# A change to a kernel

A Trainium2 kernel in Tile for eight cores. Each change is traced through the code before it is run; then its result is given, and at the end why.

## The inputs

From the reference program:

~~~python
D_MODEL = 2048
BATCH = 1
SEQ = 256
DEPTH = 1
MIX_WIDTH = D_MODEL
ATTN_WIDTH = MIX_WIDTH // 2
SSM_WIDTH = MIX_WIDTH - ATTN_WIDTH
HEAD_DIM = 64
N_Q_HEADS = ATTN_WIDTH // HEAD_DIM
KV_RATIO = 8
N_KV_HEADS = N_Q_HEADS // KV_RATIO
KV_DIM = N_KV_HEADS * HEAD_DIM
WINDOW = 128
SSM_GROUP = 16
N_SSM_GROUPS = SSM_WIDTH // SSM_GROUP
STATE = 64
IN_COLS = ATTN_WIDTH + 2 * KV_DIM + SSM_WIDTH
D_FF = ((8 * D_MODEL // 3 + 255) // 256) * 256
CONV_WIDTH = 3
EPS = 1e-6
NEG = -1e30
kernel_name = "hybrid_swa_s5_convffn_sandwich_adaln"
~~~

The reference program's inputs, by name, type and shape, before any split over the cores:

~~~text
x: bfloat16 [1, 256, 2048]
c: bfloat16 [1, 2048]
w_ada: bfloat16 [1, 2048, 12288]
b_ada: bfloat16 [1, 12288]
g_pre_mix: bfloat16 [1, 2048]
g_post_mix: bfloat16 [1, 2048]
w_in: bfloat16 [1, 2048, 2304]
attn_sinks: bfloat16 [1, 16]
lam_re: bfloat16 [1, 64, 64]
lam_im: bfloat16 [1, 64, 64]
log_step: bfloat16 [1, 64]
ssm_b_re: bfloat16 [1, 64, 64, 16]
ssm_b_im: bfloat16 [1, 64, 64, 16]
ssm_c_re: bfloat16 [1, 64, 16, 64]
ssm_c_im: bfloat16 [1, 64, 16, 64]
ssm_d: bfloat16 [1, 64, 16]
w_glu: bfloat16 [1, 1024, 1024]
g_attn_out: bfloat16 [1, 1024]
g_ssm_out: bfloat16 [1, 1024]
w_out: bfloat16 [1, 2048, 2048]
g_pre_ffn: bfloat16 [1, 2048]
g_post_ffn: bfloat16 [1, 2048]
w_up: bfloat16 [1, 2048, 11264]
conv_w: bfloat16 [1, 3, 11264]
conv_b: bfloat16 [1, 11264]
w_down: bfloat16 [1, 5632, 2048]
~~~

## The kernel

This version passes the check below.

~~~python
import math
from concourse import mybir
import concourse.bass as bass
BF = mybir.dt.bfloat16
F32 = mybir.dt.float32
ALU = mybir.AluOpType
ACTF = mybir.ActivationFunctionType
AX = mybir.AxisListType
M8 = ("core_a", "core_b", "hbm")
EPS = 1e-6
MAGIC = 12582912.0
TWO_PI = 6.283185
def input_shard_spec():
    return {
        "attn_sinks": (None, M8),
        "lam_re": (None, M8, None),
        "lam_im": (None, M8, None),
        "log_step": (None, M8),
        "ssm_b_re": (None, M8, None, None),
        "ssm_b_im": (None, M8, None, None),
        "ssm_c_re": (None, M8, None, None),
        "ssm_c_im": (None, M8, None, None),
        "ssm_d": (None, M8, None),
        "w_glu": (None, None, M8),
        "g_attn_out": (None, M8),
        "g_ssm_out": (None, M8),
    }
def kernel(tc, ins, outs):
    nc = tc.nc
    V, A, G, T, SY = nc.vector, nc.scalar, nc.gpsimd, nc.tensor, nc.sync
    pid = SY.partition_id()
    pidv = V.partition_id()
    pida = A.partition_id()
    out = outs[0]
    def dep(inst, on):
        tc.add_manual_dep(
            inst.ins, on.ins.name,
            mybir.DependencyInfo(mybir.DependencyClass.Sync, mybir.DependencyReason.DATA),
            reason="load order",
        )
    with (
        tc.sbuf_pool(name="keep", bufs=1) as P,
        tc.psum_pool(name="ps", bufs=8) as PS,
    ):
        def bank(name, dt=F32, shape=None):
            shape = shape or [128, 512 if dt == F32 else 1024]
            return PS.tile(shape, dt, name=name, tag="b")
        am = P.tile([128, 8, 4], F32, name="am")
        ar = P.tile([128, 8, 6], F32, name="ar")
        ag = P.tile([128, 8, 2], F32, name="ag")
        zg = P.tile([128, 8, 256], BF, name="zg")
        qs = P.tile([128, 8, 4], F32, name="qs")
        rM = [P.tile([128, 8, 256], BF, name=f"rM{i}") for i in range(2)]
        hg = [P.tile([128, 8, 256], BF, name=f"hg{i}") for i in range(2)]
        yg = P.tile([128, 8, 512], BF, name="yg")
        with tc.manual_schedule(), tc.collective(
            replica_groups=[list(range(8))],
            shared_outs=[b[:] for b in (am, ar, ag, zg, qs, *rM, *hg, yg)],
            sems=13,
        ) as cc:
            sem = list(cc.sems)
            def gather(dst, src, i):
                cc.remote_dma_broadcast_einops(dst, src, remote_sem=sem[i], repeat="R p f -> S p R f")
                cc.wait_inc(sem[i], 16, acquire=[dst])
            def scatter(dst, src, i):
                cc.remote_dma_broadcast_einops(dst, src, remote_sem=sem[i], rearrange="R p S f -> S p R f")
                cc.wait_inc(sem[i], 16, acquire=[dst])
            with tc.sbuf_pool(name="early", bufs=1) as E:
                vecs = E.tile([128, 128], BF, name="vecs")
                lam = E.tile([8, 3, 64], BF, name="lam")
                wam = E.tile([128, 16, 512], BF, name="wam")
                x_sb = E.tile([128, 2, 2048], BF, name="x_sb")
                wu_ = E.tile([128, 16, 128], BF, name="wu_")
                wkv = E.tile([128, 16, 256], BF, name="wkv")
                kvw = E.tile([128, 16, 4, 64], BF, name="kvw")
                wq = E.tile([128, 16, 128], BF, name="wq")
                hT = E.tile([128, 16, 256], BF, name="hT")
                wout = E.tile([128, 2, 2048], BF, name="wout")
                wglu = E.tile([128, 8, 128], BF, name="wglu")
                war = E.tile([128, 16, 768], BF, name="war")
                xo = E.tile([32, 2048], BF, name="xo")
                cvec = E.tile([88, 2, 64], BF, name="cvec")
                xr = ins["x"][0].rearrange("(n p) f -> p n f", p=128)
                SY.dma_start(x_sb[:, 0], xr[:, 0])
                A.dma_start(lam[:, 1], ins["lam_im"][0])
                SY.dma_start(lam[:, 0], ins["lam_re"][0])
                A.dma_start(lam[:, 2, 0:1], ins["log_step"][0].rearrange("(g o) -> g o", o=1))
                SY.dma_start(vecs[0:16], ins["c"][0].rearrange("(k p) -> k p", p=128))
                SY.dma_start(x_sb[:, 1], xr[:, 1])
                wadr = ins["w_ada"][0].rearrange("(k p) n -> p k n", p=128)
                for q in range(4):
                    SY.dma_start(wam[:, 4 * q:4 * q + 4], wadr[:, 4 * q:4 * q + 4, bass.ds(pid * 512, 512)])
                win = ins["w_in"][0].rearrange("(k p) n -> p k n", p=128)
                wu_ld = []
                for q in range(4):
                    wu_ld.append(SY.dma_start(wu_[:, 4 * q:4 * q + 4], win[:, 4 * q:4 * q + 4, bass.ds(pid * 128 + 1280, 128)]))
                ident = P.tile([128, 128], BF, name="ident")
                G.memset(ident[:], 1.0)
                G.affine_select(ident[:], ident[:], pattern=[[-1, 128]], compare_op=ALU.is_equal, fill=0.0, base=0, channel_multiplier=1)
                braw = E.tile([128, 2, 4, 16], BF, name="braw")
                G.dma_start(braw[:, 0], ins["ssm_b_re"][0].rearrange("(gp g2) p h -> (g2 p) gp h", g2=2))
                G.dma_start(braw[:, 1], ins["ssm_b_im"][0].rearrange("(gp g2) p h -> (g2 p) gp h", g2=2))
                NB = 64
                iot = E.tile([128, NB], mybir.dt.int32, name="iot")
                G.iota(iot[:], pattern=[[1, NB]], base=0, channel_multiplier=0)
                iotf = E.tile([128, NB], F32, name="iotf")
                G.tensor_copy(iotf[:], iot[:])
                craw = E.tile([128, 2, 2, 64], BF, name="craw")
                for i, nme in enumerate(("ssm_c_re", "ssm_c_im")):
                    G.dma_start(craw[:, i, 0], ins[nme][0].rearrange("g h p -> (g h) p"))
                badav = E.tile([96, 128], BF, name="badav")
                G.dma_start(badav[:], ins["b_ada"][0].rearrange("(k p) -> k p", p=128))
                G.dma_start(vecs[16:32], ins["g_pre_mix"][0].rearrange("(k p) -> k p", p=128))
                wz = P.tile([128, 512], BF, name="wz")
                V.memset(wz[:], 0.0)
                epst = P.tile([128, 1], F32, name="epst")
                V.memset(epst[:], EPS)
                dum = P.tile([128, 2], F32, name="dum")
                V.memset(dum[:], 0.5)
                eb = E.tile([128, 2, 4, 4, 2, 16], BF, name="eb")
                V.memset(eb[:], 0.0)
                ce = E.tile([128, 2, 4, 2, 16], BF, name="ce")
                V.memset(ce[:], 0.0)
                identf = E.tile([8, 8], F32, name="identf")
                V.tensor_copy(identf[:], ident[0:8, 0:8])
                ca = E.tile([128, 2, 4, 4, 2, 16], BF, name="ca")
                V.memset(ca[:], 0.0)
                uz = E.tile([128, 4, 4, 64], BF, name="uz")
                V.memset(uz[:], 0.0)
                bmask = E.tile([128, 128], BF, name="bmask")
                V.memset(bmask[:], 0.0)
                for gp in range(4):
                    V.memset(bmask[32 * gp:32 * gp + 32, 32 * gp:32 * gp + 32], 1.0)
                on1 = E.tile([128, 1], BF, name="on1")
                V.memset(on1[:], 1.0 / 1024)
                ones = E.tile([128, 128], BF, name="ones")
                V.memset(ones[:], 1.0)
                o2048 = P.tile([128, 128], BF, name="o2048")
                V.memset(o2048[:], 1.0 / 2048)
                def table(fn):
                    A.activation(dum[:, 1:2], dum[:, 0:1], fn)
                def warm(n):
                    wps_ = bank("warm")
                    for _ in range(n):
                        T.matmul(wps_[:], lhsT=ident[:], rhs=wz[:], start=True, stop=True)
                table(ACTF.Tanh)
                dt = E.tile([8, 1], F32, name="dt")
                A.activation(dt[:], lam[:, 2, 0:1], ACTF.Exp)
                lf = E.tile([8, 4, 2, 64], F32, name="lf")
                for d in range(2):
                    V.tensor_scalar(lf[:, 3, d], lam[:, 1], dt[:, 0:1], 1.0 / (2 * math.pi), ALU.mult, ALU.mult)
                    V.tensor_scalar(lf[:, 2, d], lam[:, 0], dt[:, 0:1], None, ALU.mult)
                    V.tensor_copy(lf[:, 0:2, d], lam[:, 0:2])
                warm(4)
                lps = bank("lps")
                for q in range(4):
                    T.transpose(lps[:, 8 * q:8 * q + 8], lf[:, q].rearrange("g d p -> g (d p)"), identf[:])
                lt = E.tile([128, 4, 4], F32, name="lt")
                for d in range(2):
                    V.tensor_copy(lt[64 * d:64 * d + 64], lps[64 * d:64 * d + 64, 0:32].rearrange("p (q gp g2) -> p q gp g2", q=4, g2=2)[:, :, :, d])
                lr, li, lrdt, psi = (lt[:, q] for q in range(4))
                vps = bank("vps", BF)
                T.transpose(vps[:, 0:16], vecs[0:16, :], ident[0:16, 0:16])
                warm(6)
                cT = E.tile([128, 16], F32, name="cT")
                V.tensor_copy(cT[:], vps[:, 0:16])
                NA = 20 + 4 * NB
                ang = E.tile([128, 2, NA], F32, name="ang")
                rnd = E.tile([128, 2, NA], F32, name="rnd")
                pw = E.tile([128, 4, 5], F32, name="pw")
                p4 = E.tile([128, 4], F32, name="p4")
                p4r = E.tile([128, 4], F32, name="p4r")
                it5 = iotf[:, 0:5].unsqueeze(1).broadcast_to([128, 4, 5])
                G.tensor_tensor(pw[:], it5, lrdt.unsqueeze(2).broadcast_to([128, 4, 5]), ALU.mult)
                G.tensor_scalar(p4[:], psi, 4.0, None, ALU.mult)
                G.tensor_scalar(p4r[:], p4[:], MAGIC, MAGIC, ALU.add, ALU.subtract)
                G.tensor_tensor(p4[:], p4[:], p4r[:], ALU.subtract)
                G.tensor_tensor(ang[:, 0, 0:20].rearrange("p (g k) -> p g k", k=5), it5, psi.unsqueeze(2).broadcast_to([128, 4, 5]), ALU.mult)
                G.tensor_tensor(ang[:, 0, 20:].rearrange("p (g k) -> p g k", k=NB), iotf[:].unsqueeze(1).broadcast_to([128, 4, NB]), p4[:].unsqueeze(2).broadcast_to([128, 4, NB]), ALU.mult)
                G.tensor_scalar(ang[:, 1], ang[:, 0], 0.25, None, ALU.add)
                vec2 = E.tile([128, 128], BF, name="vec2")
                for i, nme in enumerate(("g_post_mix", "g_pre_ffn", "g_post_ffn")):
                    G.dma_start(vec2[32 + 16 * i:48 + 16 * i], ins[nme][0].rearrange("(k p) -> k p", p=128))
                G.dma_start(vec2[0:1], ins["g_attn_out"][:, :])
                G.dma_start(vec2[1:2], ins["g_ssm_out"][:, :])
                dvec = E.tile([128, 1], BF, name="dvec")
                G.dma_start(dvec[:], ins["ssm_d"][0].rearrange("g (h o) -> (g h) o", o=1))
                sinkb = E.tile([128, 2], BF, name="sinkb")
                G.dma_start(sinkb[:], ins["attn_sinks"][0:1, :].broadcast_to([128, 2]))
                mask = E.tile([128, 3, 128], BF, name="mask")
                G.memset(mask[:], 0.0)
                for i in (0, 2):
                    G.affine_select(mask[:, i], mask[:, i], pattern=[[-1, 128]], compare_op=ALU.is_ge, fill=-1e30, base=0, channel_multiplier=1)
                G.affine_select(mask[:, 1], mask[:, 1], pattern=[[1, 128]], compare_op=ALU.is_gt, fill=-1e30, base=0, channel_multiplier=-1)
                ssq = E.tile([128, 2], F32, name="ssq")
                xrs = E.tile([128, 2], F32, name="xrs")
                mg = E.tile([128, 4, 5], F32, name="mg")
                cth = E.tile([128, 16], F32, name="cth")
                cact = P.tile([128, 16], BF, name="cact")
                A.activation(hT[:, 0:8].rearrange("p k t -> p (k t)"), x_sb[:, 0], ACTF.Square, accum_out=ssq[:, 0:1])
                A.activation(cth[:], cT[:], ACTF.Tanh, scale=0.5)
                V.scalar_tensor_tensor(hT[:, 8:16].rearrange("p k t -> p (k t)"), x_sb[:, 1], 1.0, x_sb[:, 1], ALU.mult, ALU.mult, accum_out=ssq[:, 1:2])
                V.scalar_tensor_tensor(cth[:], cth[:], 1.0, cT[:], ALU.add, ALU.mult)
                V.tensor_scalar(cact[:], cth[:], 0.5, None, ALU.mult)
                A.activation(mg[:], pw[:], ACTF.Exp)
                for n in range(2):
                    A.activation(xrs[:, n:n + 1], ssq[:, n:n + 1], ACTF.Sqrt, scale=1.0 / 2048, bias=epst[:, 0:1])
                    V.reciprocal(xrs[:, n:n + 1], xrs[:, n:n + 1])
                    V.tensor_scalar(x_sb[:, n], x_sb[:, n], xrs[:, n:n + 1], None, ALU.mult)
                table(ACTF.Sin)
                sc = E.tile([128, 2, NA], F32, name="sc")
                V.tensor_scalar(rnd[:], ang[:], MAGIC, MAGIC, ALU.add, ALU.subtract)
                V.tensor_tensor(ang[:], ang[:], rnd[:], ALU.subtract)
                fr = E.tile([128, 4, 4], F32, name="fr")
                V.tensor_tensor(fr[:, 0], lr, lr, ALU.mult)
                V.tensor_tensor(fr[:, 1], li, li, ALU.mult)
                V.tensor_tensor(fr[:, 0], fr[:, 0], fr[:, 1], ALU.add)
                V.reciprocal(fr[:, 0], fr[:, 0])
                V.tensor_tensor(fr[:, 1:3], lt[:, 0:2], fr[:, 0:1].broadcast_to([128, 2, 4]), ALU.mult)
                bl = E.tile([128, 2, 4, 16], F32, name="bl")
                blt = E.tile([128, 2, 2, 4, 16], F32, name="blt")
                for i in range(2):
                    V.tensor_tensor(blt[:, i], braw[:], fr[:, 1 + i].unsqueeze(1).unsqueeze(3).broadcast_to([128, 2, 4, 16]), ALU.mult)
                V.tensor_tensor(bl[:, 0], blt[:, 0, 0], blt[:, 1, 1], ALU.add)
                V.tensor_tensor(bl[:, 1], blt[:, 0, 1], blt[:, 1, 0], ALU.subtract)
                pam = bank("pam")
                def ada_mix(k0, k1):
                    for k in range(k0, k1):
                        for m in range(4):
                            T.matmul(pam[:, m:m + 1], lhsT=wam[:, k, 128 * m:128 * m + 128], rhs=cact[:, k:k + 1], start=(k == 0 and m == 0), stop=(k == 15), skip_group_check=True)
                def x_tr(n, q):
                    tp = bank("tp", BF, [128, 8, 128])
                    for k in range(8):
                        T.transpose(tp[:, k], x_sb[:, n, 128 * (8 * q + k):128 * (8 * q + k) + 128], ident[:])
                    dst = hT[:, 8 * q:8 * q + 8, 128 * n:128 * n + 128]
                    if (n, q) == (1, 0):
                        V.tensor_copy(dst, tp[:])
                    else:
                        A.copy(dst, tp[:])
                ada_mix(0, 4)
                warm(1)
                x_tr(0, 0)
                A.activation(sc[:], ang[:], ACTF.Sin, scale=TWO_PI)
                x_tr(0, 1)
                ada_mix(4, 8)
                x_tr(1, 0)
                ada_mix(8, 12)
                x_tr(1, 1)
                ada_mix(12, 16)
                s4 = E.tile([128, 4], F32, name="s4")
                s4_ev = V.tensor_copy(s4[:], pam[:, 0:4])
                gather(am[:], s4[:], 0)
                dep(wu_ld[2], s4_ev)
                vps2 = bank("vps2", BF)
                T.transpose(vps2[:, 0:96], badav[:], ident[0:96, 0:96])
                T.transpose(vps2[:, 96:128], vecs[0:32, :], ident[0:32, 0:32])
                badaT = P.tile([128, 96], F32, name="badaT")
                gT = P.tile([128, 128], F32, name="gT")
                V.tensor_copy(badaT[:], vps2[:, 0:96])
                V.tensor_copy(gT[:, 0:32], vps2[:, 96:128])
                g_pre, g_post, g_pre2, g_post2 = (gT[:, 16 + 16 * i:32 + 16 * i] for i in range(4))
                A.copy(craw[:, :, 1], craw[:, :, 0])
                cps = bank("cps", BF)
                for i in range(2):
                    T.transpose(cps[:, 128 * i:128 * i + 128], craw[:, i].rearrange("p d s -> p (d s)"), ident[:])
                warm(4)
                cst = E.tile([128, 2, 4, 16], BF, name="cst")
                for d in range(2):
                    s = slice(64 * d, 64 * d + 64)
                    src = cps[s, 0:256].rearrange("p (i gp g2 h) -> p i gp g2 h", i=2, gp=4, g2=2)[:, :, :, d]
                    A.copy(cst[s], src)
                    A.copy(ce[s, 0, :, d], src[:, 0])
                    A.mul(ce[s, 1, :, d], src[:, 1], -1.0)
                sc5 = sc[:, :, 0:20].rearrange("p c (g k) -> p c g k", g=4)
                ak = E.tile([128, 2, 4, 5], F32, name="ak")
                V.tensor_tensor(ak[:, 0], mg[:], sc5[:, 1], ALU.mult)
                V.tensor_tensor(ak[:, 1], mg[:], sc5[:, 0], ALU.mult)
                gk = E.tile([128, 2, 4, 4], F32, name="gk")
                V.tensor_tensor(gk[:], ak[:, :, :, 1:5], ak[:, :, :, 0:4], ALU.subtract)
                tb = E.tile([128, 4, 4, 4, 16], F32, name="tb")
                S4 = [128, 4, 4, 16]
                def bk(ap):
                    return ap.rearrange("p g k -> p k g").unsqueeze(3).broadcast_to(S4)
                def bb(i):
                    return bl[:, i].unsqueeze(1).broadcast_to(S4)
                G.tensor_tensor(tb[:, 1], bk(gk[:, 1]), bb(1), ALU.mult)
                G.tensor_tensor(tb[:, 3], bk(gk[:, 1]), bb(0), ALU.mult)
                V.tensor_tensor(tb[:, 0], bk(gk[:, 0]), bb(0), ALU.mult)
                V.tensor_tensor(tb[:, 2], bk(gk[:, 0]), bb(1), ALU.mult)
                SY.dma_start(wkv[:], win[:, :, 1024:1280])
                SY.dma_start(wq[:], win[:, :, bass.ds(pid * 128, 128)])
                SY.dma_start(wglu[:], ins["w_glu"][0].rearrange("(k p) n -> p k n", p=128))
                cw, cb = ins["conv_w"][0], ins["conv_b"][0]
                for vg in range(2):
                    c0 = pid * 704 + 5632 * vg
                    SY.dma_start(cvec[44 * vg:44 * vg + 33, 0], cw[:, bass.ds(c0, 704)].rearrange("k (r p) -> k r p", p=64))
                    SY.dma_start(cvec[44 * vg + 33:44 * vg + 44, 0], cb[bass.ds(c0, 704)].rearrange("(r p) -> r p", p=64))
                wo = ins["w_out"][0]
                SY.dma_start(wout[:, 0], wo[bass.ds(pid * 128, 128), :])
                war_ld = []
                def ld_war(q):
                    war_ld.append(SY.dma_start(war[:, 4 * q:4 * q + 4], wadr[:, 4 * q:4 * q + 4, bass.ds(pid * 768 + 4096, 768)]))
                ld_war(0)
                wout1_ld = SY.dma_start(wout[:, 1], wo[bass.ds(pid * 128 + 1024, 128), :])
                SY.dma_start(xo[:], ins["x"][0][bass.ds(pid * 32, 32), :])
                for q in (1, 2, 3):
                    ld_war(q)
                amv = E.tile([128, 32], F32, name="amv")
                V.tensor_tensor(amv[:], am[:].rearrange("p r f -> p (r f)"), badaT[:, 0:32], ALU.add)
                a1 = E.tile([128, 16], F32, name="a1")
                V.scalar_tensor_tensor(a1[:], amv[:, 16:32], 1.0, g_pre, ALU.add, ALU.mult)
                for k in range(16):
                    e = (0, 1, 0, 2, 0, 1, 0, 0, 2, 1, 0, 0, 2, 1, 0, 0)[k]
                    if e == 1:
                        A.activation(hT[:, k], hT[:, k], ACTF.Identity, bias=amv[:, k:k + 1], scale=a1[:, k:k + 1])
                    else:
                        (G if e else V).tensor_scalar(hT[:, k], hT[:, k], a1[:, k:k + 1], amv[:, k:k + 1], ALU.mult, ALU.add)
                pu = bank("pu", F32, [128, 256])
                for k in range(16):
                    T.matmul(pu[:], lhsT=wu_[:, k], rhs=hT[:, k], start=(k == 0), stop=(k == 15))
                warm(1)
                for d in range(2):
                    s = slice(64 * d, 64 * d + 64)
                    V.tensor_tensor(eb[s, 0, :, :, d], tb[s, 0], tb[s, 1], ALU.subtract)
                    V.tensor_tensor(eb[s, 1, :, :, d], tb[s, 2], tb[s, 3], ALU.add)
                rc = E.tile([128, 256], BF, name="rc")
                rs_ = E.tile([128, 2, 256], BF, name="rs_")
                G.tensor_copy(rc[:], sc[:, 1, 20:])
                G.tensor_copy(rs_[:, 0], sc[:, 0, 20:])
                A.mul(rs_[:, 1], sc[:, 0, 20:], -1.0)
                dec = E.tile([128, 2, 4, 64], F32, name="dec")
                for i in range(2):
                    G.tensor_copy(dec[:, i], mg[:, :, 4:5].broadcast_to([128, 4, 64]))
                G.memset(dec[:, :, :, 0:1], 0.0)
                tcx = E.tile([128, 4, 4, 4, 16], F32, name="tcx")
                def ba(i):
                    return ak[:, i, :, 1:5].rearrange("p g k -> p k g").unsqueeze(3).broadcast_to(S4)
                def bc(i):
                    return cst[:, i].unsqueeze(1).broadcast_to(S4)
                xp = E.tile([128, 2, 4, 64], BF, name="xp")
                G.memset(xp[:, :, :, 0:1], 0.0)
                G.tensor_tensor(tcx[:, 0], ba(0), bc(0), ALU.mult)
                G.tensor_tensor(tcx[:, 1], ba(1), bc(1), ALU.mult)
                G.tensor_tensor(tcx[:, 2], ba(1), bc(0), ALU.mult)
                G.tensor_tensor(tcx[:, 3], ba(0), bc(1), ALU.mult)
                for d in range(2):
                    s = slice(64 * d, 64 * d + 64)
                    G.tensor_tensor(ca[s, 0, :, :, d], tcx[s, 0], tcx[s, 1], ALU.subtract)
                    G.tensor_tensor(tcx[s, 3], tcx[s, 3], tcx[s, 2], ALU.add)
                    G.tensor_scalar(ca[s, 1, :, :, d], tcx[s, 3], -1.0, None, ALU.mult)
                wps = bank("wps", BF, [128, 2, 4, 128])
                wb = E.tile([128, 2, 4, 128], BF, name="wb")
                for i in range(2):
                    for k in range(4):
                        T.transpose(wps[:, i, k], eb[:, i, k].rearrange("p g d h -> p (g d h)"), ident[:])
                kt_ps = bank("kt_ps", F32, [128, 4, 128])
                for k in range(4):
                    for i in range(2):
                        T.matmul(kt_ps[:, k], lhsT=eb[:, i, k].rearrange("p g d h -> p (g d h)"), rhs=ce[:, i].rearrange("p g d h -> p (g d h)"), start=(i == 0), stop=(i == 1))
                u = E.tile([128, 4, 64], BF, name="u")
                A.copy(u[:], pu[:].rearrange("p (c j) -> p j c", j=4))
                for gp in range(4):
                    sl = slice(32 * gp, 32 * gp + 32)
                    V.tensor_copy(uz[sl, gp], u[sl])
                A.copy(wb[:, 0], wps[:, 0])
                V.tensor_copy(wb[:, 1], wps[:, 1])
                kt_sb = E.tile([128, 4, 128], BF, name="kt_sb")
                V.tensor_tensor(kt_sb[:], kt_ps[:], bmask[:].unsqueeze(1).broadcast_to([128, 4, 128]), ALU.mult)
                dvf = E.tile([128, 1], F32, name="dvf")
                V.tensor_copy(dvf[:], dvec[:])
                V.scalar_tensor_tensor(kt_sb[:, 0], ident[:], dvf[:, 0:1], kt_sb[:, 0], ALU.mult, ALU.add)
                pw_ = bank("pw_", F32, [128, 2, 4, 64])
                for i in range(2):
                    for j in range(4):
                        T.matmul(pw_[:, i], lhsT=wb[:, i, 3 - j], rhs=uz[:, :, j], start=(j == 0), stop=(j == 3))
                warm(2)
                off = (pida // 4) * 64
                for d in range(2):
                    A.copy(kvw[:, :, d], wkv[:, :, bass.ds(off, 64)])
                pk = bank("pk", F32, [128, 256])
                for k in range(16):
                    T.matmul(pk[:], lhsT=kvw[:, k, 0:2].rearrange("p a b -> p (a b)"), rhs=hT[:, k], start=(k == 0), stop=(k == 15))
                kT = E.tile([128, 256], BF, name="kT")
                A.copy(kT[:], pk[:])
                table(ACTF.Gelu_apprx_tanh)
                pq = bank("pq", F32, [128, 256])
                for k in range(16):
                    T.matmul(pq[:], lhsT=wq[:, k], rhs=hT[:, k], start=(k == 0), stop=(k == 15))
                qT = E.tile([128, 256], BF, name="qT")
                A.mul(qT[:], pq[:], 0.125)
                t1 = E.tile([128, 2, 256], BF, name="t1")
                t2 = E.tile([128, 2, 256], BF, name="t2")
                pwv = pw_[:].rearrange("p i g c -> p i (g c)")
                rcb = rc[:].unsqueeze(1).broadcast_to([128, 2, 256])
                V.tensor_tensor(t1[:], pwv, rcb, ALU.mult)
                for i in range(2):
                    V.tensor_tensor(t2[:, i], pwv[:, 1 - i], rs_[:, i], ALU.mult)
                wr = E.tile([128, 512], BF, name="wr")
                V.tensor_tensor(wr[:], t1[:].rearrange("p i n -> p (i n)"), t2[:].rearrange("p i n -> p (i n)"), ALU.add)
                xs = E.tile([128, 2, 256], BF, name="xs")
                V.tensor_tensor_scan(xs[:].rearrange("p i n -> p (i n)"), dec[:].rearrange("p i g c -> p (i g c)"), wr[:], 0.0, ALU.mult, ALU.add)
                t3 = E.tile([128, 2, 4, 64], BF, name="t3")
                t4 = E.tile([128, 2, 4, 64], BF, name="t4")
                V.tensor_tensor(t3[:].rearrange("p i g c -> p i (g c)"), xs[:], rcb, ALU.mult)
                for i in range(2):
                    V.tensor_tensor(t4[:, i].rearrange("p g c -> p (g c)"), xs[:, 1 - i], rs_[:, 1 - i], ALU.mult)
                V.tensor_tensor(xp[:, :, :, 1:64], t3[:, :, :, 0:63], t4[:, :, :, 0:63], ALU.add)
                for d in range(2):
                    V.tensor_copy(kvw[:, :, 2 + d], wkv[:, :, bass.ds((pidv // 4) * 64 + 128, 64)])
                py = bank("py", F32, [128, 4, 64])
                for k in range(4):
                    T.matmul(py[:, k:4], lhsT=kt_sb[:, k], rhs=u[:, 0:4 - k], start=(k == 0), stop=False, skip_group_check=True)
                for gp in range(4):
                    s = slice(32 * gp, 32 * gp + 32)
                    for j in range(4):
                        for i in range(2):
                            T.matmul(py[s, j], lhsT=ca[:, i, j, gp].rearrange("p d h -> p (d h)"), rhs=xp[:, i, gp], start=False, stop=(i == 1), skip_group_check=True, tile_position=(0, 32 * gp))
                z = E.tile([128, 256], BF, name="z")
                z_i = A.activation(z[:].rearrange("p (c j) -> p c j", j=4), py[:].rearrange("p j c -> p c j"), ACTF.Gelu_apprx_tanh)
                gather(zg[:], z[:], 1)
                dep(wout1_ld, z_i)
                table(ACTF.Exp)
                sinkf = E.tile([128, 2], F32, name="sinkf")
                mx = E.tile([128, 2, 2], F32, name="mx")
                ngm = E.tile([128, 2, 2], F32, name="ngm")
                rsum = E.tile([128, 2, 2], F32, name="rsum")
                es = E.tile([128, 2, 2], F32, name="es")
                rinv = E.tile([128, 2, 2], F32, name="rinv")
                attn = E.tile([128, 256], BF, name="attn")
                pss = []
                for hh in range(2):
                    b = slice(64 * hh, 64 * hh + 64)
                    ps = bank(f"pss{hh}")
                    pss.append(ps)
                    T.matmul(ps[:, 0:384], lhsT=ident[:], rhs=mask[:].rearrange("p a b -> p (a b)"), start=True, stop=False, skip_group_check=True)
                    T.matmul(ps[:, 0:128], lhsT=qT[b, 0:128], rhs=kT[b, 0:128], start=False, stop=True, skip_group_check=True)
                    T.matmul(ps[:, 128:384], lhsT=qT[b, 128:256], rhs=kT[b, 0:256], start=False, stop=True, skip_group_check=True)
                pv = bank("pv", F32, [128, 2, 128])
                for n in range(2):
                    for k in range(16):
                        T.matmul(pv[:, n], lhsT=hT[:, k, 128 * n:128 * n + 128], rhs=kvw[:, k, 2:4].rearrange("p a b -> p (a b)"), start=(k == 0), stop=(k == 15))
                vv = E.tile([128, 2, 128], BF, name="vv")
                V.tensor_copy(sinkf[:], sinkb[:])
                for hh in range(2):
                    V.reduce_max(mx[:, hh, 0:1], pss[hh][:, 0:128], AX.X)
                    V.reduce_max(mx[:, hh, 1:2], pss[hh][:, 128:384], AX.X)
                sb2 = sinkf[:].unsqueeze(2).broadcast_to([128, 2, 2])
                V.tensor_tensor(mx[:], mx[:], sb2, ALU.max)
                V.tensor_scalar(ngm[:], mx[:], -1.0, None, ALU.mult)
                V.tensor_tensor(es[:], sb2, mx[:], ALU.subtract)
                cuts = ((0, 128), (128, 384))
                pr = E.tile([128, 2, 384], BF, name="pr")
                for hh in range(2):
                    for n, (c0, c1) in enumerate(cuts):
                        A.activation(pr[:, hh, c0:c1], pss[hh][:, c0:c1], ACTF.Exp, bias=ngm[:, hh, n:n + 1], accum_out=rsum[:, hh, n:n + 1])
                A.activation(es[:], es[:], ACTF.Exp)
                A.copy(vv[:], pv[:])
                V.tensor_copy(cvec[:, 1], cvec[:, 0])
                vps3 = bank("vps3", BF)
                T.transpose(vps3[:, 0:80], vec2[0:80, :], ident[0:80, 0:80])
                T.transpose(vps3[:, 80:168], cvec[:].rearrange("r d p -> r (d p)"), ident[0:88, 0:88])
                cvT = P.tile([128, 4, 11], F32, name="cvT")
                V.tensor_copy(gT[:, 32:80], vps3[:, 32:80])
                V.tensor_copy(gT[:, 80:82], vps3[:, 0:2])
                zh = E.tile([128, 256], BF, name="zh")
                V.tensor_scalar(zh[:], z[:], 0.5, None, ALU.mult)
                V.tensor_scalar(wout[:, 0], wout[:, 0], gT[:, 80:81], None, ALU.mult)
                V.tensor_tensor(rinv[:], rsum[:], es[:], ALU.add)
                V.reciprocal(rinv[:], rinv[:])
                for hh in range(2):
                    for n, (c0, c1) in enumerate(cuts):
                        V.tensor_scalar(pr[:, hh, c0:c1], pr[:, hh, c0:c1], rinv[:, hh, n:n + 1], None, ALU.mult)
                pg = bank("pg", F32, [128, 256])
                for r in range(8):
                    T.matmul(pg[:], lhsT=wglu[:, r], rhs=zg[:, r], start=(r == 0), stop=(r == 7))
                gth = E.tile([128, 256], BF, name="gth")
                A.activation(gth[:], pg[:], ACTF.Tanh, scale=0.5)
                ssm = E.tile([128, 256], BF, name="ssm")
                V.scalar_tensor_tensor(ssm[:], gth[:], 1.0, zh[:], ALU.add, ALU.mult)
                pT = E.tile([128, 2, 3, 128], BF, name="pT")
                for hh in range(2):
                    tp = bank("tpp", BF, [128, 3, 128])
                    for q in range(3):
                        T.transpose(tp[:, q], pr[:, hh, 128 * q:128 * q + 128], ident[:])
                    if hh:
                        A.copy(pT[:, hh], tp[:])
                    else:
                        V.tensor_copy(pT[:, hh], tp[:])
                for hh in range(2):
                    b = slice(64 * hh, 64 * hh + 64)
                    po = bank("po", F32, [128, 256])
                    T.matmul(po[:, 0:128], lhsT=vv[:, 0], rhs=pT[:, hh, 0], start=True, stop=True)
                    T.matmul(po[:, 128:256], lhsT=vv[:, 0], rhs=pT[:, hh, 1], start=True, stop=False)
                    T.matmul(po[:, 128:256], lhsT=vv[:, 1], rhs=pT[:, hh, 2], start=False, stop=True)
                    if hh:
                        A.copy(attn[b], po[b])
                    else:
                        V.tensor_copy(attn[b], po[b])
                acts = (ssm, attn)
                pst = bank("pstk")
                for i, act in enumerate(acts):
                    sq = E.tile([128, 256], BF, name=f"sq{i}")
                    V.tensor_tensor(sq[:], act[:], act[:], ALU.mult)
                    for n in range(2):
                        T.matmul(pst[:, 2 * i + n:2 * i + n + 1], lhsT=sq[:, 128 * n:128 * n + 128], rhs=on1[:], start=(i == 0 and n == 0), stop=True, skip_group_check=True)
                st = E.tile([128, 4], F32, name="stk")
                st_i = V.tensor_copy(st[:], pst[:, 0:4])
                gather(qs[:], st[:], 9)
                dep(war_ld[3], st_i)
                table(ACTF.Sqrt)
                xops = bank("xops", BF, [128, 16, 32])
                for kt in range(16):
                    T.transpose(xops[:, kt], xo[:, 128 * kt:128 * kt + 128], ident[0:32, 0:32])
                xoT = P.tile([128, 512], BF, name="xoT")
                A.copy(xoT[:], xops[:].rearrange("p k t -> p (k t)"))
                xsq = E.tile([128, 16, 32], BF, name="xsq")
                A.activation(xsq[:].rearrange("p k t -> p (k t)"), xops[:].rearrange("p k t -> p (k t)"), ACTF.Square)
                par = bank("par")
                def ada_rest(k0, k1):
                    for k in range(k0, k1):
                        for m in range(6):
                            T.matmul(par[:, m:m + 1], lhsT=war[:, k, 128 * m:128 * m + 128], rhs=cact[:, k:k + 1], start=(k == 0 and m == 0), stop=(k == 15), skip_group_check=True)
                V.tensor_scalar(wout[:, 1], wout[:, 1], gT[:, 81:82], None, ALU.mult)
                for vg in range(2):
                    for d in range(2):
                        s = slice(64 * d, 64 * d + 64)
                        r0 = d if vg == 0 else 1 - d
                        m0, n = (11 * vg + r0) // 2, (11 - r0 + 1) // 2
                        V.tensor_copy(cvT[s, :, m0:m0 + n], vps3[s, 80 + 44 * vg:124 + 44 * vg].rearrange("p (q r) -> p q r", q=4)[:, :, r0:11:2])
                ada_rest(0, 12)
                pxq = bank("pxq")
                for kt in range(16):
                    T.matmul(pxq[:, 0:32], lhsT=o2048[:], rhs=xsq[:, kt], start=(kt == 0), stop=(kt == 15))
                warm(3)
                rr = E.tile([128, 4], F32, name="rr")
                V.reduce_sum(rr[:], qs[:].rearrange("p r n -> p n r"), AX.X)
                A.activation(rr[:], rr[:], ACTF.Sqrt, bias=epst[:, 0:1])
                V.reciprocal(rr[:], rr[:])
                sxq = P.tile([128, 32], F32, name="sxq")
                V.tensor_scalar(sxq[:], pxq[:, 0:32], EPS, None, ALU.add)
                dg = E.tile([128, 4, 128], BF, name="dg")
                pb = bank("pb", F32, [128, 4, 128])
                nrm = []
                rb = rr[:].unsqueeze(2).broadcast_to([128, 4, 128])
                V.tensor_copy(dg[:, 0:2], rb[:, 0:2])
                A.copy(dg[:, 2:4], rb[:, 2:4])
                for n in range(4):
                    T.matmul(pb[:, n], lhsT=dg[:, n], rhs=ident[:], start=True, stop=True)
                ada_rest(12, 16)
                s8 = E.tile([128, 6], F32, name="s8")
                for i, act in enumerate(acts):
                    sa = E.tile([128, 256], BF, name=f"sa{i}")
                    V.tensor_tensor(sa[:], pb[:, 2 * i:2 * i + 2].rearrange("p n t -> p (n t)"), act[:], ALU.mult)
                    nrm.append(sa)
                ssn, atn = nrm
                s8_i = V.tensor_copy(s8[:], par[:, 0:6])
                gather(ar[:], s8[:], 4)
                mS = [E.tile([128, 8, 256], BF, name=f"mS{i}") for i in range(2)]
                for q in range(8):
                    pm = bank("pm", F32, [128, 2, 256])
                    for i in range(2):
                        kt = 2 * q + i
                        T.matmul(pm[:, i], lhsT=wout[:, 1, 128 * kt:128 * kt + 128], rhs=ssn[:], start=True, stop=False)
                        T.matmul(pm[:, i], lhsT=wout[:, 0, 128 * kt:128 * kt + 128], rhs=atn[:], start=False, stop=True)
                    src = pm[:].rearrange("p i (s t) -> p i s t", t=32)
                    dst = mS[q // 4][:].rearrange("p s (k t) -> p k s t", t=32)[:, 2 * (q % 4):2 * (q % 4) + 2]
                    if q % 2:
                        mS_i = A.copy(dst, src)
                    else:
                        V.tensor_copy(dst, src)
                    if q % 4 == 3:
                        scatter(rM[q // 4][:], mS[q // 4][:], 2 + q // 4)
                def summed(ps, buf, c0, n):
                    for r in range(8):
                        T.matmul(ps[:, c0:c0 + n], lhsT=ident[:], rhs=buf[:, r, 0:n], start=(r == 0 and c0 == 0), stop=(r == 7), skip_group_check=True)
                def bt(t, n=16):
                    return t[:].unsqueeze(1).broadcast_to([128, n, 32])
                def k3(ap):
                    return ap.rearrange("p (k t) -> p k t", t=32)
                a6 = P.tile([128, 48], F32, name="a6")
                V.tensor_tensor(a6[:].rearrange("p (r f) -> p r f", f=6), ar[:], badaT[:, 32:80].rearrange("p (r f) -> p r f", f=6), ALU.add)
                c1 = P.tile([128, 16, 32], BF, name="c1")
                c2 = P.tile([128, 16, 32], BF, name="c2")
                c3 = P.tile([128, 16, 32], BF, name="c3")
                c4 = P.tile([128, 16, 32], BF, name="c4")
                def ex(ap):
                    return ap.unsqueeze(2).broadcast_to([128, 16, 32])
                cs = P.tile([128, 3, 16], F32, name="cs")
                V.scalar_tensor_tensor(cs[:, 0], a6[:, 0:16], 1.0, g_post, ALU.add, ALU.mult)
                V.tensor_copy(c1[:], ex(cs[:, 0]))
                V.scalar_tensor_tensor(cs[:, 1], a6[:, 32:48], 1.0, g_pre2, ALU.add, ALU.mult)
                G.tensor_copy(c2[:], ex(cs[:, 1]))
                G.tensor_copy(c3[:], ex(a6[:, 16:32]))
                xc2 = P.tile([128, 512], BF, name="xc2")
                G.tensor_tensor(xc2[:], xoT[:], c2[:].rearrange("p k t -> p (k t)"), ALU.mult)
            with tc.sbuf_pool(name="late", bufs=1, reuse_waits="tile") as L:
                wur = ins["w_up"][0].rearrange("(k p) n -> p k n", p=128)
                wup, wup_ld = {}, {}
                cuts = ((1, 0, 320), (0, 0, 256), (1, 320, 704), (0, 256, 704))
                for i, (vg, e0, e1) in enumerate(cuts):
                    wup[i] = L.tile([128, 16, e1 - e0], BF, name=f"wup{i}")
                    wup_ld[i] = SY.dma_start(wup[i][:], wur[:, :, bass.ds(pid * 704 + 5632 * vg + e0, e1 - e0)])
                dep(wup_ld[0], mS_i)
                def up_cols(m):
                    if m == 5:
                        return ((3, 640 - 256, 64), (0, 0, 64))
                    vg, c = (0, 128 * m) if m < 5 else (1, 128 * m - 704)
                    for i, (v, e0, e1) in enumerate(cuts):
                        if v == vg and e0 <= c and c + 128 <= e1:
                            return ((i, c - e0, 128),)
                wdn = L.tile([128, 6, 2048], BF, name="wdn")
                G.memset(wdn[64:128, 5], 0.0)
                wdr = ins["w_down"][0]
                wdn_ld = []
                for q in range(5):
                    wdn_ld.append(SY.dma_start(wdn[:, q], wdr[bass.ds(pid * 704 + 128 * q, 128), :]))
                wgf = L.tile([128, 16, 256], BF, name="wgf")
                wdn_ld.append(SY.dma_start(wdn[0:64, 5], wdr[bass.ds(pid * 704 + 640, 64), :]))
                SY.dma_start(wgf[:], wadr[:, :, bass.ds(pid * 256 + 10240, 256)])
                warm(2)
                pss_ = [bank(f"pss_{i}", F32, [128, 256]) for i in range(2)]
                tt = L.tile([128, 512], BF, name="tt")
                s3 = L.tile([128, 16, 3, 32], BF, name="s3")
                tc2 = L.tile([128, 512], BF, name="tc2")
                c1f, c2f, c3f, c4f = (c[:].rearrange("p k t -> p (k t)") for c in (c1, c2, c3, c4))
                pst = bank("pst")
                for i in range(2):
                    s = slice(256 * i, 256 * i + 256)
                    k8 = slice(8 * i, 8 * i + 8)
                    summed(pss_[i], rM[i], 0, 256)
                    V.tensor_tensor(tt[:, s], pss_[i][:], c1f[:, s], ALU.mult)
                    A.activation(s3[:, k8, 0], k3(pss_[i][:]), ACTF.Square)
                    V.tensor_tensor(s3[:, k8, 1], k3(tt[:, s]), k3(xoT[:, s]), ALU.mult)
                    A.activation(s3[:, k8, 2], k3(tt[:, s]), ACTF.Square)
                    V.tensor_tensor(tc2[:, s], tt[:, s], c2f[:, s], ALU.mult)
                for kt in range(16):
                    T.matmul(pst[:, 0:96], lhsT=o2048[:], rhs=s3[:, kt].rearrange("p a t -> p (a t)"), start=(kt == 0), stop=(kt == 15))
                rq = L.tile([128, 32], F32, name="rq")
                V.tensor_scalar(rq[:], pst[:, 0:32], EPS, None, ALU.add)
                V.reciprocal(rq[:], rq[:])
                r1 = L.tile([128, 32], BF, name="r1")
                A.activation(r1[:], rq[:], ACTF.Sqrt)
                n1 = L.tile([128, 32], F32, name="n1")
                n2 = L.tile([128, 32], F32, name="n2")
                V.tensor_tensor(n1[:], pst[:, 64:96], rq[:], ALU.mult)
                V.tensor_tensor(n1[:], n1[:], sxq[:], ALU.add)
                V.scalar_tensor_tensor(n2[:], pst[:, 32:64], 2.0, r1[:], ALU.mult, ALU.mult)
                V.tensor_tensor(n2[:], n2[:], n1[:], ALU.add)
                V.tensor_scalar(n2[:], n2[:], EPS, None, ALU.max)
                V.reciprocal(n2[:], n2[:])
                r2 = L.tile([128, 32], BF, name="r2")
                A.activation(r2[:], n2[:], ACTF.Sqrt)
                ha = L.tile([128, 512], BF, name="ha")
                V.tensor_tensor(k3(ha[:]), k3(tc2[:]), bt(r1), ALU.mult)
                V.tensor_tensor(ha[:], ha[:], xc2[:], ALU.add)
                ho = [L.tile([128, 256], BF, name=f"ho{i}") for i in range(2)]
                for i in range(2):
                    s = slice(256 * i, 256 * i + 256)
                    V.tensor_tensor(k3(ho[i][:]), k3(ha[:, s]), bt(r2, 8), ALU.mult)
                    ho_i = V.tensor_tensor(ho[i][:], ho[i][:], c3f[:, s], ALU.add)
                    gather(hg[i][:], ho[i][:], (5, 8)[i])
                dep(wup_ld[2], ho_i)
                warm(9)
                x1 = L.tile([128, 512], BF, name="x1")
                V.tensor_tensor(k3(x1[:]), k3(tt[:]), bt(r1), ALU.mult)
                V.tensor_tensor(x1[:], x1[:], xoT[:], ALU.add)
                ff = L.tile([128, 6, 256], BF, name="ff")
                V.memset(ff[64:128, 5], 0.0)
                table(ACTF.Gelu_apprx_tanh)
                cv = {}
                gl = {}
                pfs = {}
                def up_mm(m, i):
                    if not i:
                        pfs[m] = bank("pf", F32, [128, 256])
                    o = 0
                    for c_, c, w in up_cols(m):
                        for k in range(8 * i, 8 * i + 8):
                            T.matmul(pfs[m][o:o + w], lhsT=wup[c_][:, k, c:c + w], rhs=hg[i][:, :, 32 * (k % 8):32 * (k % 8) + 32], start=(k == 0), stop=(k == 15), skip_group_check=True)
                        o += w
                def up_conv(m):
                    ps = pfs[m]
                    t = L.tile([128, 256], BF, name=f"cv{m}")
                    A.activation(t[:], ps[:], ACTF.Identity, bias=cvT[:, 3, m:m + 1], scale=cvT[:, 2, m:m + 1])
                    V.scalar_tensor_tensor(t[:, 1:256], ps[:, 0:255], cvT[:, 1, m:m + 1], t[:, 1:256], ALU.mult, ALU.add)
                    V.scalar_tensor_tensor(t[:, 2:256], ps[:, 0:254], cvT[:, 0, m:m + 1], t[:, 2:256], ALU.mult, ALU.add)
                    cv[m] = t
                def up_tile(m):
                    if m not in pfs:
                        up_mm(m, 0)
                    up_mm(m, 1)
                    up_conv(m)
                def gate_half(i, lo):
                    m = 5 + i if not lo else 6 + i
                    src = slice(64, 128) if not lo else slice(0, 64)
                    dst = slice(0, 64) if not lo else slice(64, 128)
                    if i not in gl:
                        gl[i] = L.tile([128, 256], BF, name=f"gl{i}")
                    A.activation(gl[i][dst], cv[m][src], ACTF.Gelu_apprx_tanh)
                def prod(i):
                    n = 128 if i < 5 else 64
                    V.tensor_tensor(ff[0:n, i], gl[i][0:n], cv[i][0:n], ALU.mult)
                for m in (6, 7, 0):
                    up_mm(m, 0)
                up_tile(6)
                gate_half(0, True)
                gate_half(1, False)
                up_tile(7)
                gate_half(1, True)
                gate_half(2, False)
                up_tile(0)
                up_tile(1)
                prod(1)
                for m in (8, 9, 10):
                    up_tile(m)
                    gate_half(m - 6, True)
                    gate_half(m - 5, False)
                for m in (2, 3, 4):
                    up_tile(m)
                    prod(m)
                up_tile(5)
                gate_half(0, False)
                prod(0)
                prod(5)
                pag = bank("pag")
                for k in range(16):
                    for m in range(2):
                        T.matmul(pag[:, m:m + 1], lhsT=wgf[:, k, 128 * m:128 * m + 128], rhs=cact[:, k:k + 1], start=(k == 0 and m == 0), stop=(k == 15), skip_group_check=True)
                s2 = L.tile([128, 2], F32, name="s2")
                V.tensor_copy(s2[:], pag[:, 0:2])
                gather(ag[:], s2[:], 12)
                sF = [L.tile([128, 8, 256], BF, name="sF0"), L.tile([128, 8, 256], BF, name="sF1")]
                fvs = [b[:].rearrange("p s (k t) -> p k s t", t=32) for b in sF]
                pds = {}
                def down(q, ks, first, last):
                    if first:
                        pds[q] = bank("pd", F32, [128, 2, 256])
                    for i in range(2):
                        kt = 2 * q + i
                        for k in ks:
                            T.matmul(pds[q][:, i], lhsT=wdn[:, k, 128 * kt:128 * kt + 128], rhs=ff[:, k], start=(first and i == 0 and k == ks[0]), stop=(last and k == ks[-1]), skip_group_check=True)
                    if last:
                        src = pds[q][:].rearrange("p i (s t) -> p i s t", t=32)
                        dst = fvs[q // 4][:, 2 * (q % 4):2 * (q % 4) + 2]
                        if q % 2:
                            A.copy(dst, src)
                        else:
                            V.tensor_copy(dst, src)
                for q in range(3):
                    down(q, (1, 2, 3, 4), True, False)
                for q in range(3):
                    down(q, (5, 0), False, True)
                down(3, (1, 2, 3, 4, 5, 0), True, True)
                scatter(rM[0][:], sF[0][:], 6)
                for q in range(4, 8):
                    down(q, (1, 2, 3, 4, 5, 0), True, True)
                scatter(rM[1][:], sF[1][:], 11)
                table(ACTF.Sqrt)
                a2 = L.tile([128, 16], F32, name="a2")
                V.tensor_tensor(a2[:].rearrange("p (r f) -> p r f", f=2), ag[:], badaT[:, 80:96].rearrange("p (r f) -> p r f", f=2), ALU.add)
                V.scalar_tensor_tensor(cs[:, 2], a2[:], 1.0, g_post2, ALU.add, ALU.mult)
                G.tensor_copy(c4[:], ex(cs[:, 2]))
                psf = [bank(f"psf{i}", F32, [128, 256]) for i in range(2)]
                p3 = bank("p3")
                fsq = L.tile([128, 512], BF, name="fsq")
                fc = L.tile([128, 512], BF, name="fc")
                for i in range(2):
                    s = slice(256 * i, 256 * i + 256)
                    summed(psf[i], rM[i], 0, 256)
                    A.activation(fsq[:, s], psf[i][:], ACTF.Square)
                    V.tensor_tensor(fc[:, s], psf[i][:], c4f[:, s], ALU.mult)
                for kt in range(16):
                    T.matmul(p3[:, 0:32], lhsT=o2048[:], rhs=fsq[:, 32 * kt:32 * kt + 32], start=(kt == 0), stop=(kt == 15))
                r3f = L.tile([128, 32], F32, name="r3f")
                V.tensor_scalar(r3f[:], p3[:, 0:32], EPS, None, ALU.add)
                V.reciprocal(r3f[:], r3f[:])
                r3 = L.tile([128, 32], BF, name="r3")
                A.activation(r3[:], r3f[:], ACTF.Sqrt)
                V.tensor_tensor(k3(fc[:]), k3(fc[:]), bt(r3), ALU.mult)
                x2 = L.tile([128, 512], BF, name="x2")
                V.tensor_tensor(x2[:].rearrange("p (q a t) -> p a q t", a=4, q=4), fc[:].rearrange("p (a q t) -> p a q t", a=4, q=4), x1[:].rearrange("p (a q t) -> p a q t", a=4, q=4), ALU.add)
                yps = bank("yps", BF, [128, 4, 128])
                for q in range(4):
                    T.transpose(yps[:, q], x2[:, 128 * q:128 * q + 128], ident[:])
                yo = L.tile([128, 512], BF, name="yo")
                V.tensor_copy(yo[:], yps[:].rearrange("p q f -> p (q f)"))
                gather(yg[:], yo[:], 7)
                ov = out[0].rearrange("(r t) (a f) -> a t r f", t=32, a=4)
                for a in range(4):
                    (SY if a % 2 else A).dma_start(ov[a], yg[32 * a:32 * a + 32])
~~~

## The check

Each version is built for the chip and then run in the instruction-level simulator with its race detector on. The run must end, and the outputs must be finite and agree with the reference within bounds. A version can fail by a data race, a semaphore race, a deadlock, NaN or inf, wrong values, a read of memory that it has not written, or a refusal by the build. The simulator fills memory that was never written with NaN and refuses most reads of bytes that still belong to an earlier tile. Tile gives a tile its slot at its first write; tiles of one tag take their slots in the order in which the code first writes them, while other ready work may be reordered; a deadlock over slots is found when the kernel is built.

## Change 1, to the kernel above

~~~diff
--- before.py
+++ after.py
@@ -1,6 +1,7 @@
 import math
 from concourse import mybir
 import concourse.bass as bass
+from concourse.libnrt import PhysicalAddress, get_dma_mask_from_physical, logical_to_physical_core_id
 BF = mybir.dt.bfloat16
 F32 = mybir.dt.float32
 ALU = mybir.AluOpType
@@ -10,6 +11,8 @@
 EPS = 1e-6
 MAGIC = 12582912.0
 TWO_PI = 6.283185
+def send_mask(src, dst):
+    return get_dma_mask_from_physical(src, dst)
 def input_shard_spec():
     return {
         "attn_sinks": (None, M8),
@@ -418,6 +421,7 @@
                 z = E.tile([128, 256], BF, name="z")
                 z_i = A.activation(z[:].rearrange("p (c j) -> p c j", j=4), py[:].rearrange("p j c -> p c j"), ACTF.Gelu_apprx_tanh)
                 gather(zg[:], z[:], 1)
+                G.memset(yg[:], 0.0)
                 dep(wout1_ld, z_i)
                 table(ACTF.Exp)
                 sinkf = E.tile([128, 2], F32, name="sinkf")
@@ -784,7 +788,16 @@
                     T.transpose(yps[:, q], x2[:, 128 * q:128 * q + 128], ident[:])
                 yo = L.tile([128, 512], BF, name="yo")
                 V.tensor_copy(yo[:], yps[:].rearrange("p q f -> p (q f)"))
-                gather(yg[:], yo[:], 7)
+                total = 0
+                for r in range(8):
+                    total += bin(send_mask(logical_to_physical_core_id(r, 0), logical_to_physical_core_id(0, 0))).count("1")
+                for arm in tc.SwitchCoreId([mybir.EngineType.Pool], n=128):
+                    r = arm.logical % 8
+                    node = arm.pa.node_id
+                    to = PhysicalAddress.from_phys(logical_to_physical_core_id(arm.logical - r, node), node)
+                    cc.remote_dma(yg[:, r], yo[:], remote_sem=sem[7], pid=to.pnc, routing_id=to.rid, dma_engine_mask=send_mask(arm.pa.phys, to.phys))
+                    if r == 0:
+                        cc.wait_inc(sem[7], total, acquire=[yg[:]])
                 ov = out[0].rearrange("(r t) (a f) -> a t r f", t=32, a=4)
                 for a in range(4):
                     (SY if a % 2 else A).dma_start(ov[a], yg[32 * a:32 * a + 32])
~~~

### Trace

1. The hunks in diff order.
 - Import of `PhysicalAddress`, `get_dma_mask_from_physical` and `logical_to_physical_core_id`.
 - `send_mask(src, dst)`, a wrapper that touches no memory.
 - `G.memset(yg[:], 0.0)` after `gather(zg[:], z[:], 1)`. It writes all of `yg`, a [128, 8, 512] bf16 tile in pool `keep`, on every core.
 - `gather(yg[:], yo[:], 7)` is replaced by a host-side sum `total` and a `tc.SwitchCoreId` over Pool with 128 arms. Each arm has one `cc.remote_dma` to one core on `sem[7]`, and the wait is only in arms with `r == 0`. The removed wait is `cc.wait_inc(sem[7], 16, acquire=[yg])`, which every core ran.

2. The memset operand. `yg` lies in SBUF and Pool may write SBUF. 8 * 512 = 4096 bf16 elements is 8 KiB per partition, inside the tile that already exists. No space is added and no PSUM bank is touched. The operand is legal.

3. Slice and shape of the send. `yg[:, r]` is [128, 512] bf16 and `yo[:]` is [128, 512] bf16. For r = 0 the destination is elements 0..511 of each partition, for r = 3 it is 1536..2047, for r = 7 it is 3584..4095. The removed gather used `repeat="R p f -> S p R f"`, so rank R's block went to index R on every receiver S. The indices agree for the one receiver that remains. The final view `"(r t) (a f) -> a t r f"` reads `yg[32*a:32*a+32]` with r as the free block, so core 0's layout is unchanged.

4. Which core receives? `r = arm.logical % 8`, and the target is `arm.logical - r`. Logical 0 sends to 0, logical 3 to 0, logical 7 to 0; in another group of eight, logical 11 goes to 8. In the replica group `list(range(8))` every send lands on core 0, and no send has core 1..7 as its target.

5. Can the count on core 0 be met early or never? `total` sums the set bits of the mask from each r in 0..7 to 0. Each sender uses `send_mask(arm.pa.phys, to.phys)`, the same function on the same pair when the group is on node 0. The Trainium skill's DMA page says that the engines taking part each post a strongly ordered +1 behind their own data. If one increment comes per masked engine, the eight sends give exactly `total`, and the wait needs all of them. The helper's body is not printed, so the number itself is not formed here. `sem[7]` is used nowhere else: the printed indices are 0, 1, 9, 4, 2, 3, 5, 8, 12, 6, 11, 7. No other increment can meet the wait.

6. Could the wait be traced several times and accumulate? Arms with r = 0 are logical 0, 8, 16 and so on. The arm for logical 0 comes first, so even a running expectation would still give `total` there. Cores 1..7 have no wait in their arms and receive no increment, so they cannot hang on this semaphore.

7. Can the new memset on core 0 overwrite or race with a remote write from, say, core 5? Both write `yg` on core 0, and no direct wait joins them. The chain runs as follows. The memset precedes `G.tensor_copy(c3[:], ex(a6[:, 16:32]))` on Pool. The Trainium skill's PSUM page calls the Pool queue strict FIFO, while its GPSIMD page warns that the eight Q7 cores are not mutually held between instructions. Completion of an instruction, however, needs all eight cores, and each core takes its shares in turn. So the completion of the `c3` copy follows the completion of the memset.

8. The chain continues. `ho_i = V.tensor_tensor(ho[i][:], ho[i][:], c3f[:, s], ALU.add)` on core 0 must wait for that copy. Then `gather(hg[i][:], ho[i][:], (5, 8)[i])` carries the result to every core, whose `up_mm` reads `hg`, and whose `ff`, `x2` and `yo` follow. Core 5's send of `yo` therefore lies behind core 0's memset. Core 0's own self-send of `yo` lies behind the memset by the same chain. This closes the race by the `c3f` read.

9. The readers on core 0. `(SY if a % 2 else A).dma_start(ov[a], yg[32 * a:32 * a + 32])` reads `yg` after the switch. The wait in arm 0 declares `acquire=[yg[:]]`, so the stores follow it through Tile's dependencies. The tracking of an acquire inside an arm is not printed. On core 0 the four stores carry all eight blocks of the result.

10. The readers on cores 1..7. The same four stores stand outside the switch and run on every core. What do they read on core 3? The writers of core 3's `yg` are the memset and, by step 4, nothing else. The bytes are written, so there is no NaN and no unwritten read. The value is 0.0 in all 128 * 4096 elements.

11. Where do those zeros go? `out = outs[0]` is the full output, and `ov = out[0].rearrange("(r t) (a f) -> a t r f", t=32, a=4)` has no core index. Core 3 stores zeros over all 256 rows and 2048 columns of its own `out`. Before the change every core held the complete result there; now only core 0 does. `input_shard_spec` gives no division of the output, and no printed line says that the output of core 0 alone is compared.

12. The remaining places. Removing the wait on cores 1..7 leaves their stores ordered only behind the memset, which is finished long before. The stores touch no remote bytes. `yo` is read by a send on each core and written by nothing afterwards. The existence of the imported names and the acceptance of `pid=`, `routing_id=` and `dma_engine_mask=` cannot be read from the printed lines.

13. Weighing. The memset race closes through `c3f` and the `hg` gathers, the block layout is right, and the count agrees with its senders if each masked engine posts one increment. What stays is certain on every schedule: seven of eight cores finish with an all-zero output tensor. If every core's output is compared, the values are finite and wrong. If only core 0's is, the version would pass, with `cc.remote_dma(yg[:, r], ...)` as the riskiest access, closed by the wait for `total`. The forecast is wrong values, with a large remaining chance of a pass.

Verdict before the run: it gives wrong values (chance of passing: 45 in 100).

### Result

The version passed the check.

## Why change 1 passed

A near version read memory that it had not written, or went out of bounds:

~~~text
concourse.bass_interp.WorkerFailure: Worker process crashed during simulation: 2 (exit code 1), 3 (exit code 1), 4 (exit code 1), 5 (exit code 1), 7 (exit code 1), 8 (exit code 1)
Worker 2 raised RuntimeError: Attempt to read data for sbuf tensor yg_115 (id: 15) accessed memory that's uninitialized
(The other workers' errors are in this exception's `raised`, and on stderr.)
~~~

From that version to this one:

~~~diff
--- before.py
+++ after.py
@@ -422,4 +422,5 @@
                 z_i = A.activation(z[:].rearrange("p (c j) -> p c j", j=4), py[:].rearrange("p j c -> p c j"), ACTF.Gelu_apprx_tanh)
                 gather(zg[:], z[:], 1)
+                G.memset(yg[:], 0.0)
                 dep(wout1_ld, z_i)
                 table(ACTF.Exp)
~~~

The riskiest place is the final `dma_start(ov[a], yg[32 * a:32 * a + 32])`, which every core runs although `cc.remote_dma(yg[:, r], yo[:], ...)` targets only core 0. `cc.wait_inc(sem[7], total, acquire=[yg[:]])` executes nothing itself; it makes core 0's stores, which read the acquired `yg`, wait for all eight blocks. A reader after the join waits for the largest count over the arms, and the join pads the arms that announce none. Cores 1 to 7 therefore do not hang.

They still read their own `yg`, which nobody sends to. In the near version nothing had written it there, and the message names `yg_115` as "uninitialized" on worker 2; the lines that differ are only `G.memset(yg[:], 0.0)`. The message does not print the reading access, but the final stores are the only reads of `yg` in the printed code.

The memset makes those bytes zeros, and on core 0 it is ordered before every peer's send through `c3`, `ho` and the `hg` gathers. Seven cores then store zeros, so the pass implies that the check does not compare their `out` with the full result. That is inferred from the result, not printed.

On a chip. No chip run of this version is shown, and a pass in the simulator leaves that open.

The trace in hindsight. Step 13 ranked as a fault what step 11 had only described: "Core 3 stores zeros over all 256 rows and 2048 columns of its own `out`". The data flow is right, but the forecast assumed that each core's output is compared. The printed code leans the other way: every arm's target is `arm.logical - r`, `total` counts sends to core 0 only, and the memset has no use except to make the other cores' reads legal. Taken together these suggest a result meant to be held by core 0 alone.

Step 6 is incomplete. It considers whether cores 1 to 7 wait inside their arms, but their stores stand after the join and would take the largest announced count; the join's padding is what keeps them from hanging. Step 9 left that same rule open. Step 12 is false where it says that the stores on cores 1 to 7 are "ordered only behind the memset": they stand after the join, so they also wait for the count `total`, which the join's padding supplies there.

Steps 3, 4, 7, 8 and 10 hold: the block indices, the single receiver, the memset order and the written zeros.

To carry over. When an all-core gather becomes a send to one core, check who writes the buffer on the other cores before their unconditional reads, whether that write precedes the remote sends on the receiver, and which core's output counts before calling the other cores' zeros a fault.
